# A change to a kernel

A Trainium2 kernel in raw Bass. Each change is traced through the code before it is run; then its result is given, and at the end why.

## The inputs

From the reference program:

~~~python
D_MODEL = 1024
BATCH = 1
SEQ = 1024
DEPTH = 1
DEC_BATCH = 1
DEC_SEQ = 64
PAST_LEN = 512
CHUNK = 64
CONV_W = 4
D_RNN = 1024
RG_BLOCKS = 8
RG_BW = D_RNN // RG_BLOCKS
RG_C = 8.0
D_ML = 2 * D_MODEL
H_ML = 8
DH_IN = D_ML // H_ML
DK = 128
DV = 256
D_FF = 4 * D_MODEL
EPS = 1e-6
IN_SIZES = (D_RNN, D_RNN, D_ML, D_ML, H_ML, H_ML, D_MODEL, D_MODEL)
D_IN_TOTAL = 2 * D_RNN + 2 * D_ML + 2 * H_ML + 2 * D_MODEL
kernel_name = 'hawk_mlstm_parallel_streaming_step'
~~~

The reference program's inputs, by name, type and shape:

~~~text
x_prompt: float32 [1, 1024, 1024]
x_sample: float32 [1, 64, 1024]
state_rglru_conv: float32 [1, 1, 3, 1024]
state_rglru_h: float32 [1, 1, 1024]
state_mlstm_conv: float32 [1, 1, 3, 2048]
state_mlstm_C: float32 [1, 1, 8, 256, 128]
state_mlstm_n: float32 [1, 1, 8, 128]
state_mlstm_m: float32 [1, 1, 8]
norm_mix: float32 [1, 1024]
w_in: float32 [1, 1024, 8208]
b_if: float32 [1, 16]
conv_rglru_w: float32 [1, 4, 1024]
conv_rglru_b: float32 [1, 1024]
rglru_wa: float32 [1, 8, 128, 128]
rglru_ba: float32 [1, 1024]
rglru_wx: float32 [1, 8, 128, 128]
rglru_bx: float32 [1, 1024]
rglru_lambda: float32 [1, 1024]
conv_mlstm_w: float32 [1, 4, 2048]
conv_mlstm_b: float32 [1, 2048]
mlstm_wq: float32 [1, 8, 256, 128]
mlstm_wk: float32 [1, 8, 256, 128]
mlstm_wv: float32 [1, 8, 256, 256]
w_branch_a: float32 [1, 1024, 1024]
w_branch_b: float32 [1, 2048, 1024]
w_out: float32 [1, 1024, 1024]
norm_mlp: float32 [1, 1024]
w_mlp_up: float32 [1, 1024, 4096]
w_mlp_down: float32 [1, 4096, 1024]
norm_final: float32 [1024]
~~~

## The kernel

This version passes the check below. Parts that the changes do not touch are left out, as marked.

~~~python
from contextlib import ExitStack
import numpy as np
import concourse.bass as bass
from concourse import mybir
F32 = mybir.dt.float32
F32R = mybir.dt.float32r
ACT = mybir.ActivationFunctionType
ALU = mybir.AluOpType
P = 128
D_MODEL = 1024
SEQ = 1024
DEC_SEQ = 64
CONV_W = 4
TAIL = CONV_W - 1
HEADS = 8
DK = 128
DV = 256
D_RNN = 1024
D_ML = HEADS * DV
D_FF = 4 * D_MODEL
EPS = 1e-6
RG_C = 8.0
KB = D_MODEL // P
GAP = 4
SAMPLE0 = SEQ + GAP
CARRY = SAMPLE0 - 1
COLS = SAMPLE0 + DEC_SEQ
TILES = 3
TW = COLS // TILES
BANK = 512
CH = 128
NCH = SEQ // CH + 1
KEY0 = [CH * c for c in range(NCH - 1)] + [COLS - CH]
COL0 = [CH * c for c in range(NCH - 1)] + [SAMPLE0]
VW = DV + 1
CLEN = [CH] * (NCH - 1) + [DEC_SEQ]
CHUNK = 512
W_RG = 0
W_GATES = W_RG + 5 * KB
W_AO = W_GATES + 2
W_X0 = W_AO + 4 * KB
W_HEAD = W_X0 + 4
PER_HEAD = 14
W_GB = W_HEAD + PER_HEAD * HEADS - 4
W_OUT = W_GB + 2 * KB
W_MLP = W_OUT + 2 * KB
GROUPS = D_FF // D_MODEL
W_END = W_MLP + 32 * GROUPS
A_RG, B_RG = 1, 1
A_G = A_RG + 2 * KB
B_G = B_RG + 2 * KB
A_AO, B_AO = A_G + 1, B_G
A_X0, B_X0 = A_AO + KB, B_AO + KB
A_HD, B_HD = A_X0 + 1, B_X0 + 1
A_GB, B_GB = A_HD + 8 * HEADS - 1, B_HD + 8 * HEADS - 1
A_WO, B_WO = A_GB + 4, B_GB + 4
A_ML, B_ML = A_WO + 4, B_WO + 4
A_N2 = A_ML + 4
A_N3 = A_ML + 8 * GROUPS + 1
S_ID = 0
S_MASK = 128
S_MASK8 = 256
S_RG = 320
S_ML = S_RG + 8 * 13
S_GAIN = S_ML + 16 * 8
S_N0 = S_GAIN + 24
S_BIF = S_N0 + 8
S_M0 = S_BIF + 1
S_COLS = S_M0 + 1
XC, R, I, TH, G, SQ, H, GG = range(8)
IG, LF, EM, FF, MASK, MM, AR, EE = range(8)
ROWS_DVE, ROWS_ACT = 18, 7
FREE = 1
GELU_C = 0.044715
GELU_K = 0.7978845608028654
def build(nc, x_t, small_d, rowmask_d, w_d, c0_d, rows_d, mixa_d, y_d, conv_d, hlast_d, c_d, n_d, m_d):
    outer = ExitStack()
    sb_in = lambda st, name, shape, dt=F32: st.enter_context(nc.sbuf_tensor(name, shape, dt))
    sb = lambda name, shape, dt=F32: sb_in(outer, name, shape, dt)
    sem = lambda name: outer.enter_context(nc.semaphore(name))
    ps = outer.enter_context(nc.psum_tensor("ps", [P, 8, BANK], F32))
    slot_a, slot_b = ps[:, 0:3, 0:TW], ps[:, 3:6, 0:TW]
    slots = [slot_a, slot_b]
    u_hi = sb("u_hi", [P, KB, COLS], F32R)
    u_lo = sb("u_lo", [P, KB, COLS], F32R)
    acc = sb("acc", [P, KB, COLS])
    w_raw = sb("w_raw", [P, 2, CHUNK])
    w_hi = sb("w_hi", [P, 2, CHUNK], F32R)
    w_lo = sb("w_lo", [P, 2, CHUNK], F32R)
    small = sb("small", [P, S_COLS])
    ones = sb("ones", [P, P])
    eps_c = sb("eps_c", [P, 1])
    warm = sb("warm", [P, 1])
    rstd = sb("rstd", [P, COLS])
    cso = sb("cso", [P, 24, 6])
    hso = sb("hso", [P, KB, 2])
    nso = sb("nso", [P, HEADS, 2])
    mso = sb("mso", [HEADS, 2])
    with ExitStack() as st:
        p0 = sb_in(st, "p0", [P, 4, COLS])
    with ExitStack() as st:
        ya_hi = sb_in(st, "ya_hi", [P, KB, COLS], F32R)
        ya_lo = sb_in(st, "ya_lo", [P, KB, COLS], F32R)
        rpre = sb_in(st, "rpre", [P, COLS + TAIL])
        rx_hi = sb_in(st, "rx_hi", [P, COLS], F32R)
        rx_lo = sb_in(st, "rx_lo", [P, COLS], F32R)
        c8 = sb_in(st, "c8", [P, 8, KB])
        rp = sb_in(st, "rp", [P, 13])
        rc8 = sb_in(st, "rc8", [P, 1])
        rcol = sb_in(st, "rcol", [P, NCH])
    with ExitStack() as st:
        yb_hi = sb_in(st, "yb_hi", [P, 2, COLS], F32R)
        yb_lo = sb_in(st, "yb_lo", [P, 2, COLS], F32R)
        xm_hi = sb_in(st, "xm_hi", [P, 2, COLS], F32R)
        xm_lo = sb_in(st, "xm_lo", [P, 2, COLS], F32R)
        preq = sb_in(st, "preq", [P, COLS + TAIL])
        vt = sb_in(st, "vt", [P, NCH * VW])
        bc = sb_in(st, "bc", [P, 3, COLS])
        cst = sb_in(st, "cst", [P, 2, VW])
        csm = sb_in(st, "csm", [P, VW])
        kt = sb_in(st, "kt", [P, 2, P])
        sw = sb_in(st, "sw", [P, 2, P])
        zw = sb_in(st, "zw", [P, 2, P])
        bp = sb_in(st, "bp", [P, 2, 8])
        ecol = sb_in(st, "ecol", [P, 2, NCH, HEADS])
        hcol = sb_in(st, "hcol", [P, 2, NCH])
# ... lines 127 to 136 left out
    vt3 = vt[:].rearrange("p (c v) -> p c v", v=VW)
    conv1, conv2 = vt[:, 0:COLS], vt[:, COLS:2 * COLS]
    s_small, s_rowmask, s_raw0, s_raw1 = sem("small_in"), sem("rowmask_in"), sem("raw0_in"), sem("raw1_in")
    s_raw = [s_raw0, s_raw1]
    s_x = [sem(f"x_in{j}") for j in range(KB)]
    s_whi, s_wlo = sem("chunk_hi"), sem("chunk_split")
    s_chunk = sem("chunk_multiplied")
    s_drA, s_drB = sem("slot_a_drained"), sem("slot_b_drained")
    s_dr = [s_drA, s_drB]
    s_va, s_k_mm, s_r_mm, s_bb = sem("v_first_mm"), sem("k_mm"), sem("r_mm"), sem("branch_b_even_mm")
    s_out = sem("stored")
    s_const, s_const_dve = sem("constants_set"), sem("pads_zeroed")
    r_cs, r_hs, m_cs2, m_dec = sem("rg_tails"), sem("rg_h_out"), sem("ml_tails"), sem("ml_decays")
    s_sq, s_ssum, s_norm, s_std, s_rstd, s_nhi, s_nlo = [sem(n) for n in (
        "squared", "squares_summed", "norm_mm", "std", "rstd", "normed_hi", "normed_lo")]
    n_diag, n_bc, n_out = sem("rstd_diagonals"), sem("rstd_broadcast_mm"), sem("rstd_out")
    s_sp, s_spv = sem("softplus_act"), sem("softplus_dve")
    (r_pre, r_tap0, r_g, r_xhi, r_sq, r_th, r_tg, r_a, r_gain, r_yhi) = [sem("rg_" + n) for n in (
        "pre", "tap0", "g", "x_hi", "sq", "th", "tg", "a", "gain", "y_hi")]
    (r_rp, r_pad, r_conv, r_xlo, r_inner, r_ix, r_a2, r_p, r_b, r_fix, r_scan, r_gg, r_y, r_ylo) = [
        sem("rg_" + n) for n in ("params", "pads", "conv", "x_lo", "inner", "ix", "a2", "p", "b", "carry",
                                 "scan", "gg", "y", "y_lo")]
    w_pre, w_act, w_dve, w_tr, w_col, w_colz, w_st = [sem("rows_" + n) for n in (
        "pre", "act", "dve", "transposed", "cols", "cols_zeroed", "stored")]
    ao_sig, ao_st = sem("ga_sigmoid"), sem("mix_a_stored")
    (m_xhi, m_tap0, m_sig, m_chi, m_v, m_e, m_kt, m_zs, m_yhi) = [sem("ml_" + n) for n in (
        "x_hi", "tap0", "sig", "c_hi", "v", "e", "kt", "zs", "y_hi")]
    (m_bp, m_pad, m_xlo, m_conv, m_silu, m_clo, m_hcol, m_mask, m_qw, m_sw, m_c, m_rec, m_hn, m_y, m_ylo,
     m_cs, m_no) = [sem("ml_" + n) for n in (
         "params", "pads", "x_lo", "conv", "silu", "c_lo", "head_cols", "masked", "qw", "scores_w", "state", "rec",
         "h", "y", "y_lo", "sample_n", "n_out")]
    m_s_mm, m_u_mm, m_o_mm = sem("scores_mm"), sem("state_mm"), sem("h_mm")
    m_one, m_z, m_oe = sem("ml_v_ones"), sem("ml_z"), sem("ml_o_out")
# ... lines 170 to 181 left out
    def as3(ap):
        return ap.rearrange("p (a b) -> p a b", a=TILES)
    def blk(t, n):
        if isinstance(n, int):
            return t[:, n, :]
        return t[:, bass.ds(n, 1), :].rearrange("p a c -> p (a c)")
    def gain(n):
        return small[:, S_GAIN + n:S_GAIN + n + 1]
    def gain2(n):
        if isinstance(n, int):
            return small[:, S_GAIN + KB + n:S_GAIN + KB + n + 1]
        return small[:, bass.ds(n + S_GAIN + KB, 1)]
    def a_up(g, half):
        return (A_ML if isinstance(g, int) and g == 0 else A_ML + 1, B_ML)[half] + 8 * g
    def loop(eng, n, body):
        with eng.Fori(0, n) as i:
            body(i)
# ... lines 199 to 205 left out
        def more(i):
            for c in range(2):
                src = w_d[bass.ds(sp.snap(2 * i + 2 + c), 1)].rearrange("a p m -> p (a m)")
                sp.wait_ge(s_wlo, 2 * i + c + 1)
                sp.dma_start(w_raw[:, c, :], src).then_inc(s_raw[c], 16)
# ... lines 211 to 226 left out
    def _(pool):
        nc.gpsimd.memset(ones[:], 1.0).then_inc(s_const, 1)
        nc.gpsimd.memset(eps_c[:], EPS).then_inc(s_const, 1)
        one = ones[:, 0:1].broadcast_to([P, CHUNK])
        pool.wait_ge(s_const, 1)
        def split(c, j, first):
            pool.wait_ge(s_raw[c], 16 * j + 16)
            if not first:
                pool.wait_ge(s_chunk, 2 * j + c - 1)
            nc.gpsimd.tensor_tensor(w_hi[:, c, :], w_raw[:, c, :], one, ALU.mult).then_inc(s_whi, 1)
            pool.wait_ge(s_whi, 2 * j + c + 1)
            nc.gpsimd.tensor_tensor(w_lo[:, c, :], w_raw[:, c, :], w_hi[:, c, :].bitcast(F32),
                                    ALU.subtract).then_inc(s_wlo, 1)
        split(0, 0, True)
        split(1, 0, True)
        def both(i):
            split(0, i + 1, False)
            split(1, i + 1, False)
        loop(pool, W_END // 2 - 1, both)
    @block.tensor
    def _(pe):
        def product(slot, blocks, rhs_hi, rhs_lo, before=None, done=None):
            last_k = len(blocks) - 1
            for k, (chunk, ws, off, last) in enumerate(blocks):
                if chunk is not None:
                    pe.wait_ge(s_wlo, chunk + 1)
                if before is not None:
                    before(k)
                hi, lo = w_hi[:, ws, off:off + P], w_lo[:, ws, off:off + P]
                for n, (w, r) in enumerate(((hi, rhs_hi), (hi, rhs_lo), (lo, rhs_hi))):
                    for t in range(TILES):
                        mm = nc.tensor.matmul(slots[slot][:, t, :], w, r(k)[:, t * TW:(t + 1) * TW],
                                              start=(k == 0 and n == 0), stop=(k == last_k and n == 2))
                if last:
                    mm.then_inc(s_chunk, 1)
                elif k == last_k and done is not None:
                    mm.then_inc(done, 1)
        def full(chunk):
            return [(chunk + k // 4 if k % 4 == 0 else None, k // 4, (k % 4) * P, k % 4 == 3) for k in range(KB)]
        def full_odd(chunk):
            return [(c, 1 - ws, off, last) for c, ws, off, last in full(chunk)]
        U = (lambda k: u_hi[:, k, :], lambda k: u_lo[:, k, :])
        def norm_sum(src, wait):
            wait()
            for t in range(TILES):
                mm = nc.tensor.matmul(slot_a[:, t, :], ones[:], src[:, t * TW:(t + 1) * TW], start=True, stop=True)
            mm.then_inc(s_norm, 1)
        def first_norm():
            pe.wait_ge(s_const, 2)
            pe.wait_ge(s_ssum, KB)
            for c in range(NCH):
                mm = nc.tensor.matmul(ps[:, 6, c:c + 1], p0[:, 2, KEY0[c]:KEY0[c] + CH], ones[:, 0:1],
                                      start=True, stop=True)
            mm.then_inc(s_norm, 1)
        def broadcast(t):
            pe.wait_ge(n_diag, 2)
            if t == 2:
                pe.wait_ge(n_out, 1)
            nc.tensor.matmul(ps[:, 6 + t % 2, 0:TW], ones[:], p0[:, 3, t * TW:(t + 1) * TW],
                             start=True, stop=True).then_inc(n_bc, 1)
        def rg(i, first=False):
            for half in range(2):
                start = first and half == 0
                c = W_RG + 10 * i + 5 * half
                pick = full_odd if half else full
                a0, b0 = A_RG + 4 * i + 2 * half, B_RG + 4 * i + 2 * half
                pe.wait_ge(s_drA, a0)
                product(0, pick(c), *U, before=(lambda k: pe.wait_ge(s_nlo, k + 1)) if start else None)
                pe.wait_ge(s_drB, b0)
                if start:
                    first_norm()
                product(1, pick(c + 2), *U, before=(lambda k: broadcast(k - 2) if 2 <= k < 5 else None)
                        if start else None)
                x = (lambda k: rx_hi[:], lambda k: rx_lo[:])
                pe.wait_ge(s_drA, a0 + 1)
                pe.wait_ge(r_xlo, 2 * i + half + 1)
                product(0, [(c + 4, half, 0, False)], *x, done=s_r_mm)
                pe.wait_ge(s_drB, b0 + 1)
                product(1, [(None, half, P, True)], *x)
        rg(0, True)
        with pe.Fori(1, KB // 2) as i:
            rg(i)
        pe.wait_ge(s_drA, A_G)
        product(0, full(W_GATES), *U)
        def ao(n):
            pe.wait_ge(s_drB, B_AO + n)
            product(1, full(W_AO + 4 * n), *U)
            pe.wait_ge(s_drA, A_AO + n)
            product(0, full(W_AO + 4 * n + 2), lambda k: ya_hi[:, k, :], lambda k: ya_lo[:, k, :],
                    before=lambda k: pe.wait_ge(r_ylo, k + 1 + FREE))
        loop(pe, KB, ao)
        pe.wait_ge(w_dve, ROWS_DVE)
        pe.wait_ge(w_act, ROWS_ACT)
        for r, row in enumerate((EE, MASK)):
            for c in range(NCH):
                o = (r * NCH + c) * HEADS
                mm = nc.tensor.transpose(ps[:, 6, o:o + HEADS], acc[0:HEADS, row, KEY0[c]:KEY0[c] + CH],
                                         small[0:HEADS, S_ID:S_ID + HEADS])
        mm.then_inc(w_tr, 1)
        def xm(chunk, a, b):
            pe.wait_ge(s_drA, a)
            product(0, full(chunk), *U)
            pe.wait_ge(s_drB, b)
            product(1, full(chunk + 2), *U)
        xm(W_X0, A_X0, B_X0)
        pe.wait_ge(w_colz, 1)
        def head(h, last):
            c0, a0, b0 = W_HEAD + PER_HEAD * h, A_HD + 8 * h, B_HD + 8 * h
            C = (lambda k: xc_hi[:, k, :], lambda k: xc_lo[:, k, :])
            pe.wait_ge(s_drA, a0)
            product(0, [(c0, 0, 0, False), (None, 0, P, False)], *C,
                    before=lambda k: pe.wait_ge(m_clo, 2 * h + k + 1), done=s_k_mm)
            pe.wait_ge(s_drB, b0)
            product(1, [(None, 0, 2 * P, False), (None, 0, 3 * P, True)], *C)
            pe.wait_ge(s_wlo, c0 + 2)
            pe.wait_ge(s_drA, a0 + 1)
            for c in range(NCH):
# ... lines 344 to 352 left out
                if c == 5:
                    mm.then_inc(s_va, 1)
            mm.then_inc(s_chunk, 1)
            def scores(c):
                if c == 0:
                    pe.wait_ge(s_drB, b0 + 1)
                    pe.wait_ge(s_drA, a0 + 2)
                k0, t0, n = KEY0[c], COL0[c], CLEN[c]
                nc.tensor.matmul(ps[:, 6 + c % 2, 0:n], kz[:, k0:k0 + CH], preq[:, t0:t0 + n], start=True, stop=True)
                nc.tensor.transpose(ps[:, 2 + 3 * (c % 2), 0:P], kz[:, k0:k0 + CH],
                                    small[:, S_ID:S_ID + P]).then_inc(m_s_mm, 1)
# ... lines 364 to 407 left out
            Y = (lambda k: yb_hi[:, k, :], lambda k: yb_lo[:, k, :])
            for m in range(KB):
                ws, off = (m // 2) % 2, (m % 2) * 2 * P
                first = c1 + m // 2 if m % 2 == 0 else None
                pe.wait_ge(s_dr[m % 2], (b1 if m % 2 else a1) + m // 2)
                product(m % 2, [(first, ws, off, False), (None, ws, off + P, m % 2 == 1)], *Y,
                        before=lambda k: pe.wait_ge(m_ylo, 2 * h + k + 1), done=s_bb)
        loop(pe, HEADS - 1, lambda h: head(h, False))
        head(HEADS - 1, True)
        def gb(i):
            for half in range(2):
                pe.wait_ge(s_dr[half], (A_GB, B_GB)[half] + i)
                product(half, full(W_GB + 4 * i + 2 * half), *U)
        loop(pe, KB // 2, gb)
        A = (lambda k: act_hi[:, k, :], lambda k: act_lo[:, k, :])
        def wo(i):
            for half in range(2):
                pe.wait_ge(s_dr[half], (A_WO, B_WO)[half] + i)
                product(half, full(W_OUT + 4 * i + 2 * half), *A, before=lambda k: pe.wait_ge(g_lo, k + 1))
        loop(pe, KB // 2, wo)
        def up(g, a):
            def pair(i):
                for half in range(2):
                    pe.wait_ge(s_dr[half], (a, B_ML)[half] + 8 * g + i)
                    product(half, full(W_MLP + 32 * g + 4 * i + 2 * half), *U,
                            before=lambda k: pe.wait_ge(s_nlo, KB + k + 1))
            loop(pe, KB // 2, pair)
        def down(g):
            def pair(i):
                for half in range(2):
                    pe.wait_ge(s_dr[half], (A_ML + 1, B_ML)[half] + 8 * g + 4 + i)
                    product(half, full(W_MLP + 32 * g + 16 + 4 * i + 2 * half), *A,
                            before=lambda k: pe.wait_ge(h_lo, 8 * g + k + 1 + FREE))
            loop(pe, KB // 2, pair)
        def n2():
            pe.wait_ge(s_drA, A_N2)
            pe.wait_ge(o_ssum, KB)
        def group(g):
            up(g, A_ML + 1)
            down(g)
# ... lines 448 to 452 left out
        def n3():
            pe.wait_ge(s_drA, A_N3)
            pe.wait_ge(f_ssum, KB)
        norm_sum(tmp[:, 1, :], n3)
    @block.scalar
    def _(act):
        def a(out, in_, f, inc, **kw):
            nc.scalar.activation(out, in_, f, **kw).then_inc(inc, 1)
        act.sem_inc(s_drA, 1)
        act.sem_inc(s_drB, 1)
        act.sem_inc(ao_st, 16)
        act.sem_inc(m_cout, 16)
        act.wait_ge(s_const, 2)
        act.wait_ge(s_small, 16)
        act.wait_ge(s_spv, 1)
        a(c8[:, 2, :], c8[:, 1, :], ACT.Exp, s_sp, scale=-1.0)
        for j in range(KB):
            act.wait_ge(s_x[j], 16)
            a(u_hi[:, j, :], acc[:, j, :], ACT.Copy, s_nhi, scale=gain(j))
            if j >= 2:
                act.wait_ge(s_ssum, j - 1)
            a(p0[:, j % 2, :], acc[:, j, :], ACT.Square, s_sq)
        def std(n, dst):
            act.wait_ge(s_norm, n + 1)
            nc.scalar.activation(as3(dst), slot_a, ACT.Sqrt, scale=1.0 / D_MODEL, bias=eps_c[:, 0:1])\
                .then_inc(s_drA, 1)
        act.wait_ge(s_norm, 1)
        a(rcol[:], ps[:, 6, 0:NCH], ACT.Sqrt, s_std, scale=1.0 / D_MODEL, bias=eps_c[:, 0:1])
        for t in range(TILES):
            act.wait_ge(n_bc, t + 1)
            a(rstd[:, t * TW:(t + 1) * TW], ps[:, 6 + t % 2, 0:TW], ACT.Copy, n_out)
        def convolve(n):
            act.wait_ge(r_pad, n + 1)
            a(acc[:, XC, :], rpre[:, 0:COLS], ACT.Identity, r_tap0, scale=rp[:, 0:1], bias=rp[:, 4:5])
        def x_hi(n):
            act.wait_ge(r_conv, TAIL * n + TAIL)
            a(rx_hi[:], acc[:, XC, :], ACT.Copy, r_xhi)
        def gates_out(n):
            act.wait_ge(s_r_mm, n + 1)
            nc.scalar.activation(as3(acc[:, R, :]), slot_a, ACT.Sigmoid, bias=rp[:, 5:6]).then_inc(s_drA, 1)
            act.wait_ge(s_chunk, W_RG + 5 * n + 5)
            nc.scalar.activation(as3(acc[:, I, :]), slot_b, ACT.Sigmoid, bias=rp[:, 6:7]).then_inc(s_drB, 1)
        def y_hi(n):
            act.wait_ge(r_y, n + 1)
            a(blk(ya_hi, n), acc[:, GG, :], ACT.Copy, r_yhi)
        def rg(n, last):
            act.wait_ge(s_drB, B_RG + 2 * n + 1)
            a(acc[:, SQ, :], acc[:, G, :], ACT.Square, r_sq)
            act.wait_ge(s_drA, A_RG + 2 * n + 2)
            a(acc[:, TH, :], acc[:, R, :], ACT.Tanh, r_th, scale=rc8[:, 0:1])
            act.wait_ge(r_inner, n + 1)
            a(acc[:, SQ, :], acc[:, SQ, :], ACT.Tanh, r_tg, scale=GELU_C * GELU_K)
            act.wait_ge(r_th, n + 1)
            a(acc[:, R, :], acc[:, R, :], ACT.Exp, r_a, scale=rc8[:, 0:1])
            if not last:
                act.wait_ge(r_ix, n + 1)
                convolve(n + 1)
            act.wait_ge(r_p, n + 1)
            a(acc[:, TH, :], acc[:, TH, :], ACT.Sqrt, r_gain, scale=-1.0)
            if not last:
                x_hi(n + 1)
                nc.scalar.activation(warm[:], eps_c[:], ACT.Sigmoid).then_inc(s_warm, 1)
                act.wait_ge(r_scan, n + 1)
                gates_out(n + 1)
            y_hi(n)
# ... lines 518 to 526 left out
        a(row(IG), row(IG), ACT.Identity, w_act, bias=small[0:HEADS, S_BIF:S_BIF + 1])
        act.wait_ge(s_drA, A_AO)
        a(row(LF), acc[32:32 + HEADS, LF, :], ACT.Identity, w_act, bias=small[32:32 + HEADS, S_BIF:S_BIF + 1])
        def ao(n):
            act.wait_ge(s_drB, B_AO + n + 1)
            a(rpre[:, 0:COLS], rpre[:, 0:COLS], ACT.Sigmoid, ao_sig)
            dst = mixa_d[bass.ds(n, 1)].rearrange("a p c -> p (a c)")
            act.wait_ge(s_drA, A_AO + n + 1)
            act.dma_start(dst, rpre[:, 0:COLS]).then_inc(ao_st, 16)
        act.wait_ge(w_dve, 1)
        a(row(EM), row(EM), ACT.Exp, w_act, scale=-1.0)
        act.wait_ge(w_act, 3)
        a(row(EM), row(EM), ACT.Ln, w_act, bias=ones[0:HEADS, 0:1])
        ao(0)
        act.wait_ge(w_dve, 7)
        a(row(EM), row(MM), ACT.Exp, w_act, scale=-1.0)
# ... lines 543 to 551 left out
        def xm(h):
            for cb in range(2):
                act.wait_ge(m_pad, 4 * h + 2 * cb + 2)
                a(xm_hi[:, cb, :], preq[:, TAIL:], ACT.Copy, m_xhi)
                if cb:
                    act.wait_ge(m_clo, 2 * h + 1)
                a(conv1, preq[:, 0:COLS], ACT.Identity, m_tap0, scale=bp[:, cb, 0:1], bias=bp[:, cb, 4:5])
                act.wait_ge(m_conv, TAIL * (2 * h + cb) + TAIL)
                a(conv2, conv1, ACT.Sigmoid, m_sig)
                act.wait_ge(m_silu, 2 * h + cb + 1)
                a(xc_hi[:, cb, :], conv1, ACT.Copy, m_chi)
        def load_head(h):
            one = bass.ds(h, 1)
            src = rows_d[one].rearrange("a r c -> a (r c)")
            act.dma_start(bc[:, 0:2, :].rearrange("p r c -> p (r c)"),
                          src[:, 0:2 * COLS].broadcast_to([P, 2 * COLS])).then_inc(m_bc, 16)
            act.dma_start(csm[:, 0:DV], c0_d[one].rearrange("a p v -> p (a v)")).then_inc(m_c0, 16)
        act.wait_ge(s_chunk, W_X0 + 2)
        act.wait_ge(w_st, 48)
        act.wait_ge(ao_st, 16 * KB + 16)
# ... lines 572 to 574 left out
        def head(h, last):
# ... lines 576 to 578 left out
            nc.scalar.activation(as3(kz), slot_a, ACT.Copy).then_inc(s_drA, 1)
            act.wait_ge(s_chunk, c0 + 1)
            nc.scalar.activation(as3(preq[:, 0:COLS]), slot_b, ACT.Copy, scale=float(DK) ** -0.5)\
                .then_inc(s_drB, 1)
# ... lines 583 to 589 left out
            nc.scalar.activation(vt3[:, 0:6, 0:DV], half_v(0, 6), ACT.Copy).then_inc(s_drA, 1)
            act.wait_ge(s_chunk, c0 + 2)
            nc.scalar.activation(vt3[:, 6:NCH, 0:DV], half_v(3, NCH - 6), ACT.Copy).then_inc(s_drB, 1)
            def keys(c):
                act.wait_ge(m_s_mm, NCH * h + c + 1)
                if c >= 2:
                    act.wait_ge(m_u_mm, NCH * h + c - 1)
                a(kt[:, c % 2, :], ps[:, 2 + 3 * (c % 2), 0:P], ACT.Copy, m_kt, scale=hcol[:, 1, c:c + 1])
# ... lines 598 to 627 left out
        def load(dram, n, dst, inc):
            act.dma_start(dst, dram[bass.ds(n, 1)].rearrange("a p c -> p (a c)")).then_inc(inc, 16)
        for half in range(2):
            load(mixa_d, half, tmp[:, 2 + half, :], g_in[half])
        def gb(i, last):
            for half in range(2):
                n = 2 * i + half
                act.wait_ge(s_dr[half], (A_GB, B_GB)[half] + i + 1)
                a(tmp[:, half, :], tmp[:, half, :], ACT.Sigmoid, g_sig)
                act.wait_ge(g_mix, n + 1)
                a(blk(act_hi, n), tmp[:, half, :], ACT.Copy, g_hi)
                if not last:
                    load(mixa_d, n + 2, tmp[:, 2 + half, :], g_in[half])
# ... lines 641 to 645 left out
        def wo(i, last):
            for half in range(2):
                n = 2 * i + half
                act.wait_ge(s_dr[half], (A_WO, B_WO)[half] + i + 1)
                a(blk(u_hi, n), blk(acc, n), ACT.Identity, s_nhi, scale=gain2(n))
                a(tmp[:, 2, :], blk(acc, n), ACT.Square, o_sq)
                if not last:
                    load(x_t, n + 2, tmp[:, half, :], o_in[half])
        loop(act, KB // 2 - 1, lambda i: wo(i, False))
        wo(KB // 2 - 1, True)
        def up(g):
            def pair(i):
                for half in range(2):
                    j = 8 * g + 2 * i + half
                    act.wait_ge(s_chunk, W_MLP + 32 * g + 4 * i + 2 * half + 2)
                    act.wait_ge(h_s, j - 1 + 2 * FREE)
                    nc.scalar.activation(as3(tmp[:, half, :]), slots[half], ACT.Relu).then_inc(s_dr[half], 1)
                    act.wait_ge(s_dr[half], a_up(g, half) + i + 1)
                    a(blk(act_hi, 2 * i + half), tmp[:, half, :], ACT.Square, h_hi)
            loop(act, KB // 2, pair)
        up(0)
        act.wait_ge(s_norm, 2)
        nc.scalar.activation(as3(tmp[:, 3, :]), slot_a, ACT.Identity, scale=1.0 / D_MODEL, bias=eps_c[:, 0:1])\
            .then_inc(s_drA, 1)
        with act.Fori(1, GROUPS) as g:
            up(g)
        def final(i):
            for half in range(2):
                n = 2 * i + half
                act.wait_ge(h_acc, KB * (GROUPS - 1) + n + 1 + FREE)
                a(tmp[:, 0, :], blk(acc, n), ACT.Square, f_sq)
        loop(act, KB // 2, final)
        std(2, tmp[:, 3, :])
    @block.vector
    def _(dve):
        V = nc.vector
        def stt(out, in0, scalar, in1, op0, op1, inc):
            V.scalar_tensor_tensor(out, in0, scalar, in1, op0, op1).then_inc(inc, 1)
        def tt(out, in0, in1, op, inc):
            V.tensor_tensor(out, in0, in1, op).then_inc(inc, 1)
# ... lines 686 to 688 left out
        dve.sem_inc(h_acc, FREE)
        V.memset(rpre[:, 0:TAIL], 0.0).then_inc(s_const_dve, 1)
        dve.wait_ge(s_small, 16)
        lam = small[:, S_RG + 7:S_RG + 13 * KB:13]
        c = [c8[:, j, :] for j in range(8)]
        steps = [
            lambda: V.scalar_tensor_tensor(c[1], lam, -1.0, lam, ALU.mult, ALU.max),
            lambda: V.tensor_scalar(c[3], c[2], 2.0, None, ALU.add),
            lambda: V.reciprocal(c[4], c[3]),
            lambda: V.tensor_tensor(c[5], c[2], c[4], ALU.mult),
            lambda: V.tensor_tensor(c[6], c[5], c[5], ALU.mult),
            lambda: V.tensor_scalar(c[7], c[6], 1.0 / 15, None, ALU.mult),
        ] + [
            (lambda k=k: V.scalar_tensor_tensor(c[7], c[7], 1.0 / k, c[6], ALU.add, ALU.mult))
            for k in (13, 11, 9, 7, 5, 3)
        ] + [
            lambda: V.scalar_tensor_tensor(c[3], c[7], 1.0, c[5], ALU.add, ALU.mult),
            lambda: V.tensor_tensor(c[4], c[1], lam, ALU.subtract),
            lambda: V.tensor_scalar(c[4], c[4], -RG_C / 2, None, ALU.mult),
            lambda: V.scalar_tensor_tensor(c[0], c[3], -2 * RG_C, c[4], ALU.mult, ALU.add),
        ]
        steps[0]().then_inc(s_spv, 1)
        def rest(slot, dst, inc):
            tt(as3(dst), slot, as3(rstd[:]), ALU.mult, inc)
        for j in range(KB):
            dve.wait_ge(s_nhi, j + 1)
            stt(u_lo[:, j, :], acc[:, j, :], gain(j), u_hi[:, j, :].bitcast(F32), ALU.mult, ALU.subtract, s_nlo)
            dve.wait_ge(s_sq, j + 1)
            if j == 0:
                V.tensor_copy(p0[:, 2, :], p0[:, 0, :]).then_inc(s_ssum, 1)
            else:
                dve.wait_ge(s_ssum, j)
                tt(p0[:, 2, :], p0[:, 2, :], p0[:, j % 2, :], ALU.add, s_ssum)
        dve.wait_ge(s_std, 1)
        V.reciprocal(rcol[:], rcol[:]).then_inc(s_rstd, 1)
        dve.wait_ge(s_rstd, 1)
        ident = small[:, S_ID:S_ID + P]
        full_w, rest_w = NCH - 1, COLS - SEQ
        tt(p0[:, 3, 0:SEQ].rearrange("p (c t) -> p c t", t=CH),
           ident.rearrange("p (a t) -> p a t", a=1).broadcast_to([P, full_w, CH]),
           rcol[:, 0:full_w].rearrange("p (c a) -> p c a", a=1).broadcast_to([P, full_w, CH]), ALU.mult, n_diag)
        V.tensor_scalar(p0[:, 3, SEQ:], ident[:, CH - rest_w:], rcol[:, NCH - 1:NCH], None, ALU.mult)\
            .then_inc(n_diag, 1)
        dve.wait_ge(s_sp, 1)
        for k, step in enumerate(steps[1:]):
            dve.wait_ge(s_spv, k + 1)
            step().then_inc(s_spv, 1)
        dve.wait_ge(s_spv, len(steps))
        dve.wait_ge(s_const_dve, 1)
        dve.wait_ge(n_out, TILES)
        def tails(pre, n, inc):
            o = cso[:, bass.ds(n, 1), :].rearrange("p a s -> p (a s)")
            V.tensor_copy(o[:, 0:TAIL], pre[:, SEQ:SEQ + TAIL]).then_inc(inc, 1)
            V.tensor_copy(o[:, TAIL:], pre[:, COLS:COLS + TAIL]).then_inc(inc, 1)
        def convolve(n):
            V.tensor_copy(rp[:], small[:, bass.ds(13 * n + S_RG, 13)]).then_inc(r_rp, 1)
            V.tensor_copy(rc8[:], c8[:, 0, bass.ds(n, 1)]).then_inc(r_rp, 1)
            dve.wait_ge(s_chunk, W_RG + 5 * n + 2)
            rest(slot_a, rpre[:, TAIL:], s_drA)
            dve.wait_ge(r_rp, 2 * n + 2)
            dve.wait_ge(s_drA, A_RG + 2 * n + 1)
            V.tensor_copy(rpre[:, SAMPLE0:SAMPLE0 + TAIL], rp[:, 8:8 + TAIL]).then_inc(r_pad, 1)
            tails(rpre, n, r_cs)
            for k in range(1, CONV_W):
                dve.wait_ge(r_tap0, n + 1)
                if k > 1:
                    dve.wait_ge(r_conv, TAIL * n + k - 1)
                stt(acc[:, XC, :], rpre[:, k:k + COLS], rp[:, k:k + 1], acc[:, XC, :], ALU.mult, ALU.add, r_conv)
        def gr_out(n):
            dve.wait_ge(s_chunk, W_RG + 5 * n + 4)
            rest(slot_b, acc[:, G, :], s_drB)
        def x_lo(n):
            dve.wait_ge(r_xhi, n + 1)
            dve.wait_ge(r_conv, TAIL * n + TAIL)
            tt(rx_lo[:], acc[:, XC, :], rx_hi[:].bitcast(F32), ALU.subtract, r_xlo)
        def inner(n):
            dve.wait_ge(r_sq, n + 1)
            stt(acc[:, SQ, :], acc[:, SQ, :], 1.0 / GELU_C, acc[:, G, :], ALU.add, ALU.mult, r_inner)
        def ix(n):
            dve.wait_ge(s_drB, B_RG + 2 * n + 2)
            tt(acc[:, I, :], acc[:, I, :], acc[:, XC, :], ALU.mult, r_ix)
        def rg(n, last):
            inner(n)
            dve.wait_ge(r_tg, n + 1)
            dve.wait_ge(r_ylo, n + FREE)
            stt(acc[:, GG, :], acc[:, SQ, :], 1.0, acc[:, G, :], ALU.add, ALU.mult, r_gg)
            dve.wait_ge(r_a, n + 1)
            tt(acc[:, H, :], acc[:, R, :], acc[:, R, :], ALU.mult, r_a2)
            dve.wait_ge(r_a2, n + 1)
            stt(acc[:, TH, :], acc[:, H, :], 1.0, acc[:, TH, :], ALU.add, ALU.mult, r_p)
            if not last:
                convolve(n + 1)
            dve.wait_ge(r_gain, n + 1)
            dve.wait_ge(r_ix, n + 1)
            tt(acc[:, I, :], acc[:, I, :], acc[:, TH, :], ALU.mult, r_b)
            dve.wait_ge(r_b, n + 1)
            V.memset(acc[:, R, CARRY:CARRY + 1], 0.0).then_inc(r_fix, 1)
            V.tensor_copy(acc[:, I, CARRY:CARRY + 1], h0(n)).then_inc(r_fix, 1)
            if not last:
                x_lo(n + 1)
            dve.wait_ge(r_fix, 2 * n + 2)
            V.tensor_tensor_scan(acc[:, H, :], acc[:, R, :], acc[:, I, :], 0.0, ALU.mult, ALU.add)\
                .then_inc(r_scan, 1)
            if not last:
                gr_out(n + 1)
            dve.wait_ge(r_scan, n + 1)
            o = hso[:, bass.ds(n, 1), :].rearrange("p a s -> p (a s)")
            V.tensor_copy(o[:, 0:1], acc[:, H, SEQ - 1:SEQ]).then_inc(r_hs, 1)
            V.tensor_copy(o[:, 1:2], acc[:, H, COLS - 1:COLS]).then_inc(r_hs, 1)
            dve.wait_ge(r_gg, n + 1)
            stt(acc[:, GG, :], acc[:, GG, :], 0.5, acc[:, H, :], ALU.mult, ALU.mult, r_y)
            if not last:
                ix(n + 1)
            dve.wait_ge(r_y, n + 1)
            dve.wait_ge(r_yhi, n + 1)
            tt(blk(ya_lo, n), acc[:, GG, :], blk(ya_hi, n).bitcast(F32), ALU.subtract, r_ylo)
# ... lines 805 to 814 left out
        def ends(j, first, n):
            e = acc[0:HEADS, j, first:first + CH * n].rearrange("p (c t) -> p c t", t=CH)[:, :, CH - 1:CH]
            return e.broadcast_to([HEADS, n, CH])
# ... lines 818 to 838 left out
        assert len(row_steps) == ROWS_DVE
        dve.wait_ge(s_chunk, W_GATES + 2)
        dve.wait_ge(r_yhi, KB)
        tt(as3(row(IG)), slot_a[0:HEADS], as3(rstd[0:HEADS]), ALU.mult, w_pre)
        tt(as3(acc[32:32 + HEADS, LF, :]), slot_a[32:32 + HEADS], as3(rstd[32:32 + HEADS]), ALU.mult, s_drA)
        dve.wait_ge(w_act, 2)
        def some_rows(first, end):
            for k in range(first, end):
                if k:
                    dve.wait_ge(w_dve, k)
                if k == 1:
                    dve.wait_ge(w_act, 4)
                if k == 2:
                    dve.wait_ge(s_rowmask, 16)
                row_steps[k]().then_inc(w_dve, 1)
        def ao(n):
            dve.wait_ge(s_chunk, W_AO + 4 * n + 2)
            dve.wait_ge(ao_st, 16 * n + 16)
            rest(slot_b, rpre[:, 0:COLS], s_drB)
            dve.wait_ge(ao_sig, n + 1)
            dve.wait_ge(s_chunk, W_AO + 4 * n + 4)
            o = as3(rpre[:, 0:COLS])
            tt(o, slot_a, o, ALU.mult, s_drA)
        some_rows(0, 7)
        ao(0)
        some_rows(7, ROWS_DVE)
        with dve.Fori(1, KB) as n:
            ao(n)
        dve.wait_ge(w_tr, 1)
        V.tensor_copy(ecol[:].rearrange("p r c h -> p (r c h)"), ps[:, 6, 0:2 * NCH * HEADS]).then_inc(w_col, 1)
        dve.wait_ge(w_col, 1)
        V.memset(ecol[0:CH - DEC_SEQ, 1, NCH - 1, :], 0.0).then_inc(w_colz, 1)
        dve.wait_ge(w_st, 48)
        V.memset(acc[:], 0.0).then_inc(s_zero, 1)
        dve.wait_ge(w_colz, 1)
        dve.wait_ge(s_zero, 1)
        def xm(h, chunk, drained, between=lambda step: None):
            V.tensor_copy(bp[:].rearrange("p a b -> p (a b)"), small[:, bass.ds(16 * h + S_ML, 16)])\
                .then_inc(m_bp, 1)
            dve.wait_ge(m_bp, h + 1)
            for cb in range(2):
                other = between if cb else (lambda step: None)
                dve.wait_ge(s_chunk, chunk + 2 * cb + 2)
                rest(slots[cb], preq[:, TAIL:], s_dr[cb])
                dve.wait_ge(s_dr[cb], drained[cb])
                V.tensor_copy(preq[:, SAMPLE0:SAMPLE0 + TAIL], bp[:, cb, 5:5 + TAIL]).then_inc(m_pad, 1)
                V.memset(preq[:, 0:TAIL], 0.0).then_inc(m_pad, 1)
                tails(preq, 2 * h + cb + KB, m_cs2)
                dve.wait_ge(m_xhi, 2 * h + cb + 1)
                tt(xm_lo[:, cb, :], preq[:, TAIL:], xm_hi[:, cb, :].bitcast(F32), ALU.subtract, m_xlo)
                other(0)
                for k in range(1, CONV_W):
                    dve.wait_ge(m_tap0, 2 * h + cb + 1)
                    if k > 1:
                        dve.wait_ge(m_conv, TAIL * (2 * h + cb) + k - 1)
                    stt(conv1, preq[:, k:k + COLS], bp[:, cb, k:k + 1], conv1, ALU.mult, ALU.add, m_conv)
                    if k == 2:
                        other(1)
                other(2)
                dve.wait_ge(m_sig, 2 * h + cb + 1)
                tt(conv1, conv1, conv2, ALU.mult, m_silu)
                other(3)
                dve.wait_ge(m_chi, 2 * h + cb + 1)
                dve.wait_ge(m_silu, 2 * h + cb + 1)
                tt(xc_lo[:, cb, :], conv1, xc_hi[:, cb, :].bitcast(F32), ALU.subtract, m_clo)
        xm(0, W_X0, (A_HD, B_HD))
        def head(h, last):
            c0, a0, b0 = W_HEAD + PER_HEAD * h, A_HD + 8 * h, B_HD + 8 * h
            V.tensor_copy(hcol[:].rearrange("p r c -> p (r c)"),
                          ecol[:, :, :, bass.ds(h, 1)].rearrange("p r c a -> p (r c a)")).then_inc(m_hcol, 1)
            V.tensor_copy(csm[:, DV:], small[:, bass.ds(h + S_N0, 1)]).then_inc(m_cs, 1)
            dve.wait_ge(m_clo, 2 * h + 2)
            V.memset(vt3[:, :, DV:], 1.0).then_inc(m_one, 1)
            dve.wait_ge(m_bc, 16 * h + 16)
            V.tensor_copy(dec[:, 0:NCH - 1], bc[:, 1, CH - 1:SEQ:CH]).then_inc(m_dec, 1)
            V.tensor_copy(dec[:, NCH - 1:], bc[:, 1, COLS - 1:COLS]).then_inc(m_dec, 1)
            dve.wait_ge(m_hcol, h + 1)
            for c in range(NCH):
                t, n = slice(COL0[c], COL0[c] + CLEN[c]), CLEN[c]
                mask = small[:, S_MASK:S_MASK + n] if c < NCH - 1 else small[:, S_MASK8:S_MASK8 + n]
                stt(bc[:, 0, t], bc[:, 0, t], hcol[:, 0, c:c + 1], mask, ALU.add, ALU.add, m_mask)
            dve.wait_ge(s_drB, b0 + 1)
            dve.wait_ge(m_dec, 2 * h + 2)
            tt(bc[:, 1, :], bc[:, 1, :], preq[:, 0:COLS], ALU.mult, m_qw)
            def weigh(c):
                t0, n = COL0[c], CLEN[c]
                dve.wait_ge(m_s_mm, NCH * h + c + 1)
                dve.wait_ge(m_e, 2 * h + 2)
                if c >= 2:
                    dve.wait_ge(m_o_mm, NCH * h + c - 1)
                tt(sw[:, c % 2, 0:n], ps[:, 6 + c % 2, 0:n], bc[:, 0, t0:t0 + n], ALU.mult, m_sw)
            weigh(0)
            weigh(1)
# ... lines 932 to 972 left out
            dve.wait_ge(m_hn, h + 1)
            dve.wait_ge(s_chunk, c0 + 4)
            rest(slot_a, kz, s_drA)
            dve.wait_ge(s_chunk, c0 + 6)
            rest(slot_b, preq[:, 0:COLS], s_drB)
            dve.wait_ge(m_zs, 2 * h + 1)
            tt(bc[:, 0, :], bc[:, 0, :], kz, ALU.mult, m_y)
            dve.wait_ge(m_zs, 2 * h + 2)
            tt(bc[:, 1, :], bc[:, 1, :], preq[:, 0:COLS], ALU.mult, m_y)
            for cb in range(2):
                dve.wait_ge(m_y, 2 * h + cb + 1)
                dve.wait_ge(m_yhi, 2 * h + cb + 1)
                tt(yb_lo[:, cb, :], bc[:, cb, :], yb_hi[:, cb, :].bitcast(F32), ALU.subtract, m_ylo)
            cy = c0 + (6 if last else 10)
            def add(m):
                if m % 2 == 0:
                    dve.wait_ge(s_bb, 4 * h + m // 2 + 1)
                else:
                    dve.wait_ge(s_chunk, cy + m // 2 + 1)
                tt(as3(acc[:, m, :]), slots[m % 2], as3(acc[:, m, :]), ALU.add, s_dr[m % 2])
            done = 0
            if not last:
                done = 4
                xm(h + 1, c0 + 6, (a0 + 4, b0 + 4), add)
            for m in range(done, KB):
                add(m)
        loop(dve, HEADS - 1, lambda h: head(h, False))
        head(HEADS - 1, True)
        dve.wait_ge(s_drA, A_GB)
        dve.wait_ge(s_drB, B_GB)
        def gb(i):
            for half in range(2):
                n = 2 * i + half
                dve.wait_ge(s_chunk, W_GB + 2 * n + 2)
                rest(slots[half], tmp[:, half, :], s_dr[half])
                dve.wait_ge(g_sig, n + 1)
                tt(tmp[:, half, :], tmp[:, half, :], blk(acc, n), ALU.mult, g_t)
                dve.wait_ge(g_t, n + 1)
                dve.wait_ge(g_in[half], 16 * i + 16)
                tt(tmp[:, half, :], tmp[:, half, :], tmp[:, 2 + half, :], ALU.add, g_mix)
                dve.wait_ge(g_mix, n + 1)
                dve.wait_ge(g_hi, n + 1)
# ... lines 1015 to 1018 left out
        def wo(i):
            for half in range(2):
                n = 2 * i + half
                dve.wait_ge(s_chunk, W_OUT + 2 * n + 2)
                dve.wait_ge(o_in[half], 16 * i + 16)
                tt(as3(blk(acc, n)), slots[half], as3(tmp[:, half, :]), ALU.add, s_dr[half])
                dve.wait_ge(s_dr[half], (A_WO, B_WO)[half] + i + 1)
                dve.wait_ge(s_nhi, KB + n + 1)
                stt(blk(u_lo, n), blk(acc, n), gain2(n), blk(u_hi, n).bitcast(F32), ALU.mult, ALU.subtract, s_nlo)
                dve.wait_ge(o_sq, n + 1)
                tt(tmp[:, 3, :], tmp[:, 3, :], tmp[:, 2, :], ALU.add, o_ssum)
                dve.wait_ge(o_ssum, n + 1)
        loop(dve, KB // 2, wo)
        def up(g):
            def pair(i):
                dve.wait_ge(h_acc, KB * g + FREE)
                for half in range(2):
                    j = 8 * g + 2 * i + half
                    dve.wait_ge(s_dr[half], a_up(g, half) + i + 1)
                    dve.wait_ge(h_lo, j + FREE)
                    tt(tmp[:, 2, :], tmp[:, half, :], tmp[:, half, :], ALU.mult, h_s)
                    dve.wait_ge(h_s, j + 1 + 2 * FREE)
                    dve.wait_ge(h_hi, j + 1)
                    tt(blk(act_lo, 2 * i + half), tmp[:, 2, :],
                       blk(act_hi, 2 * i + half).bitcast(F32), ALU.subtract, h_lo)
            loop(dve, KB // 2, pair)
        def down(g, last=False):
            def pair(i):
                dve.wait_ge(h_lo, 8 * g + 8 + FREE)
                for half in range(2):
                    n = 2 * i + half
                    dve.wait_ge(s_chunk, W_MLP + 32 * g + 16 + 2 * n + 2)
                    dve.wait_ge(h_acc, KB * g + n + FREE)
                    tt(as3(tmp[:, 2, :]), slots[half], as3(tmp[:, 3, :]), ALU.mult, s_dr[half])
                    dve.wait_ge(s_dr[half], (A_ML + 1, B_ML)[half] + 8 * g + 4 + i + 1)
                    tt(blk(acc, n), blk(acc, n), tmp[:, 2, :], ALU.add, h_acc)
                    if last:
# ... lines 1056 to 1078 left out
def kernel(**inputs):
# ... lines 1080 to 1087 left out
    def tiles(w):
        k, m = w.shape
        t = w.reshape(k // (4 * P), 4, P, m // P, P).transpose(3, 0, 2, 1, 4)
        return t.reshape(m // P, k // (4 * P), P, CHUNK)
# ... lines 1092 to 1157 left out
    given = {k: nc.dram_tensor("in_" + k, v.shape, F32, kind="ExternalInput").ap() for k, v in arrays.items()}
    made = {k: nc.dram_tensor("out_" + k, s, F32, kind=kind).ap() for k, s, kind in (
# ... lines 1160 to 1181 left out
~~~

## The check

Each version is built for the chip and then run in the instruction-level simulator with its race detector on. The run must end, and the outputs must be finite and agree with the reference within bounds. A version can fail by a data race, a semaphore race, a deadlock, NaN or inf, wrong values, a read of memory that it has not written, or a refusal by the build. The simulator fills memory that was never written with NaN and refuses most reads of bytes that still belong to an earlier tile. The race detector takes semaphore waits and drains, with what follows from them, as order. Queue order serves between TensorE's matmuls and transposes, except in the row-tile case below; on another engine it does not order a compute instruction's write after an earlier compute instruction's read, whatever the distance. It also counts as data races, when nothing orders them, two engines on one PSUM bank and 32-partition quadrant, reads included; two matmuls from different row tiles of one tiling mode into one bank and quadrant; and two Pool instructions in which different Q7 cores both read or both write the same 16 partitions, the cores being counted from each operand's start partition. A wait on an engine's compute instruction covers its earlier compute instructions. Most reads of SBUF or PSUM bytes last written under another tensor's name are refused, padding included.

## Change 1, to the kernel above

~~~diff
--- before.py
+++ after.py
@@ -97,7 +97,7 @@
     nso = sb("nso", [P, HEADS, 2])
     mso = sb("mso", [HEADS, 2])
     with ExitStack() as st:
-        p0 = sb_in(st, "p0", [P, 4, COLS])
+        p0 = sb_in(st, "p0", [P, 3, COLS])
     with ExitStack() as st:
         ya_hi = sb_in(st, "ya_hi", [P, KB, COLS], F32R)
         ya_lo = sb_in(st, "ya_lo", [P, KB, COLS], F32R)
@@ -108,6 +108,7 @@
         rp = sb_in(st, "rp", [P, 13])
         rc8 = sb_in(st, "rc8", [P, 1])
         rcol = sb_in(st, "rcol", [P, NCH])
+        nsum = sb_in(st, "nsum", [P, 8 * NCH])
     with ExitStack() as st:
         yb_hi = sb_in(st, "yb_hi", [P, 2, COLS], F32R)
         yb_lo = sb_in(st, "yb_lo", [P, 2, COLS], F32R)
@@ -149,7 +150,7 @@
     r_cs, r_hs, m_cs2, m_dec = sem("rg_tails"), sem("rg_h_out"), sem("ml_tails"), sem("ml_decays")
     s_sq, s_ssum, s_norm, s_std, s_rstd, s_nhi, s_nlo = [sem(n) for n in (
         "squared", "squares_summed", "norm_mm", "std", "rstd", "normed_hi", "normed_lo")]
-    n_diag, n_bc, n_out = sem("rstd_diagonals"), sem("rstd_broadcast_mm"), sem("rstd_out")
+    n_sum, n_diag, n_bc, n_out = sem("square_sums_added"), sem("rstd_diagonals"), sem("rstd_broadcast_mm"), sem("rstd_out")
     s_sp, s_spv = sem("softplus_act"), sem("softplus_dve")
     (r_pre, r_tap0, r_g, r_xhi, r_sq, r_th, r_tg, r_a, r_gain, r_yhi) = [sem("rg_" + n) for n in (
         "pre", "tap0", "g", "x_hi", "sq", "th", "tg", "a", "gain", "y_hi")]
@@ -271,18 +272,19 @@
             for t in range(TILES):
                 mm = nc.tensor.matmul(slot_a[:, t, :], ones[:], src[:, t * TW:(t + 1) * TW], start=True, stop=True)
             mm.then_inc(s_norm, 1)
-        def first_norm():
+        def first_norm(j):
             pe.wait_ge(s_const, 2)
-            pe.wait_ge(s_ssum, KB)
+            pe.wait_ge(s_sq, j + 1)
             for c in range(NCH):
-                mm = nc.tensor.matmul(ps[:, 6, c:c + 1], p0[:, 2, KEY0[c]:KEY0[c] + CH], ones[:, 0:1],
+                o = NCH * j + c
+                mm = nc.tensor.matmul(ps[:, 6, o:o + 1], p0[:, j % 2, KEY0[c]:KEY0[c] + CH], ones[:, 0:1],
                                       start=True, stop=True)
-            mm.then_inc(s_norm, 1)
+            mm.then_inc(s_ssum, 1)
         def broadcast(t):
             pe.wait_ge(n_diag, 2)
             if t == 2:
                 pe.wait_ge(n_out, 1)
-            nc.tensor.matmul(ps[:, 6 + t % 2, 0:TW], ones[:], p0[:, 3, t * TW:(t + 1) * TW],
+            nc.tensor.matmul(ps[:, 6 + t % 2, 0:TW], ones[:], p0[:, 2, t * TW:(t + 1) * TW],
                              start=True, stop=True).then_inc(n_bc, 1)
         def rg(i, first=False):
             for half in range(2):
@@ -291,10 +293,14 @@
                 pick = full_odd if half else full
                 a0, b0 = A_RG + 4 * i + 2 * half, B_RG + 4 * i + 2 * half
                 pe.wait_ge(s_drA, a0)
-                product(0, pick(c), *U, before=(lambda k: pe.wait_ge(s_nlo, k + 1)) if start else None)
+                def ready(k):
+                    if k:
+                        first_norm(k - 1)
+                    pe.wait_ge(s_nlo, k + 1)
+                product(0, pick(c), *U, before=ready if start else None)
                 pe.wait_ge(s_drB, b0)
                 if start:
-                    first_norm()
+                    first_norm(KB - 1)
                 product(1, pick(c + 2), *U, before=(lambda k: broadcast(k - 2) if 2 <= k < 5 else None)
                         if start else None)
                 x = (lambda k: rx_hi[:], lambda k: rx_lo[:])
@@ -473,11 +479,11 @@
                 act.wait_ge(s_ssum, j - 1)
             a(p0[:, j % 2, :], acc[:, j, :], ACT.Square, s_sq)
         def std(n, dst):
-            act.wait_ge(s_norm, n + 1)
+            act.wait_ge(s_norm, n)
             nc.scalar.activation(as3(dst), slot_a, ACT.Sqrt, scale=1.0 / D_MODEL, bias=eps_c[:, 0:1])\
                 .then_inc(s_drA, 1)
-        act.wait_ge(s_norm, 1)
-        a(rcol[:], ps[:, 6, 0:NCH], ACT.Sqrt, s_std, scale=1.0 / D_MODEL, bias=eps_c[:, 0:1])
+        act.wait_ge(n_sum, 4)
+        a(rcol[:], rcol[:], ACT.Sqrt, s_std, scale=1.0 / D_MODEL, bias=eps_c[:, 0:1])
         for t in range(TILES):
             act.wait_ge(n_bc, t + 1)
             a(rstd[:, t * TW:(t + 1) * TW], ps[:, 6 + t % 2, 0:TW], ACT.Copy, n_out)
@@ -713,21 +719,23 @@
         for j in range(KB):
             dve.wait_ge(s_nhi, j + 1)
             stt(u_lo[:, j, :], acc[:, j, :], gain(j), u_hi[:, j, :].bitcast(F32), ALU.mult, ALU.subtract, s_nlo)
-            dve.wait_ge(s_sq, j + 1)
-            if j == 0:
-                V.tensor_copy(p0[:, 2, :], p0[:, 0, :]).then_inc(s_ssum, 1)
-            else:
-                dve.wait_ge(s_ssum, j)
-                tt(p0[:, 2, :], p0[:, 2, :], p0[:, j % 2, :], ALU.add, s_ssum)
+        dve.wait_ge(s_ssum, KB)
+        V.tensor_copy(nsum[:], ps[:, 6, 0:8 * NCH]).then_inc(n_sum, 1)
+        dve.wait_ge(n_sum, 1)
+        tt(nsum[:, 0:4 * NCH], nsum[:, 0:4 * NCH], nsum[:, 4 * NCH:], ALU.add, n_sum)
+        dve.wait_ge(n_sum, 2)
+        tt(nsum[:, 0:2 * NCH], nsum[:, 0:2 * NCH], nsum[:, 2 * NCH:4 * NCH], ALU.add, n_sum)
+        dve.wait_ge(n_sum, 3)
+        tt(rcol[:], nsum[:, 0:NCH], nsum[:, NCH:2 * NCH], ALU.add, n_sum)
         dve.wait_ge(s_std, 1)
         V.reciprocal(rcol[:], rcol[:]).then_inc(s_rstd, 1)
         dve.wait_ge(s_rstd, 1)
         ident = small[:, S_ID:S_ID + P]
         full_w, rest_w = NCH - 1, COLS - SEQ
-        tt(p0[:, 3, 0:SEQ].rearrange("p (c t) -> p c t", t=CH),
+        tt(p0[:, 2, 0:SEQ].rearrange("p (c t) -> p c t", t=CH),
            ident.rearrange("p (a t) -> p a t", a=1).broadcast_to([P, full_w, CH]),
            rcol[:, 0:full_w].rearrange("p (c a) -> p c a", a=1).broadcast_to([P, full_w, CH]), ALU.mult, n_diag)
-        V.tensor_scalar(p0[:, 3, SEQ:], ident[:, CH - rest_w:], rcol[:, NCH - 1:NCH], None, ALU.mult)\
+        V.tensor_scalar(p0[:, 2, SEQ:], ident[:, CH - rest_w:], rcol[:, NCH - 1:NCH], None, ALU.mult)\
             .then_inc(n_diag, 1)
         dve.wait_ge(s_sp, 1)
         for k, step in enumerate(steps[1:]):
@@ -875,29 +883,33 @@
         def xm(h, chunk, drained, between=lambda step: None):
             V.tensor_copy(bp[:].rearrange("p a b -> p (a b)"), small[:, bass.ds(16 * h + S_ML, 16)])\
                 .then_inc(m_bp, 1)
+            def xm_out(cb):
+                dve.wait_ge(s_chunk, chunk + 2 * cb + 2)
+                rest(slots[cb], preq[:, TAIL:], s_dr[cb])
+            xm_out(0)
             dve.wait_ge(m_bp, h + 1)
             for cb in range(2):
                 other = between if cb else (lambda step: None)
-                dve.wait_ge(s_chunk, chunk + 2 * cb + 2)
-                rest(slots[cb], preq[:, TAIL:], s_dr[cb])
                 dve.wait_ge(s_dr[cb], drained[cb])
                 V.tensor_copy(preq[:, SAMPLE0:SAMPLE0 + TAIL], bp[:, cb, 5:5 + TAIL]).then_inc(m_pad, 1)
                 V.memset(preq[:, 0:TAIL], 0.0).then_inc(m_pad, 1)
                 tails(preq, 2 * h + cb + KB, m_cs2)
                 dve.wait_ge(m_xhi, 2 * h + cb + 1)
                 tt(xm_lo[:, cb, :], preq[:, TAIL:], xm_hi[:, cb, :].bitcast(F32), ALU.subtract, m_xlo)
-                other(0)
                 for k in range(1, CONV_W):
+                    other(k - 1)
                     dve.wait_ge(m_tap0, 2 * h + cb + 1)
                     if k > 1:
                         dve.wait_ge(m_conv, TAIL * (2 * h + cb) + k - 1)
                     stt(conv1, preq[:, k:k + COLS], bp[:, cb, k:k + 1], conv1, ALU.mult, ALU.add, m_conv)
-                    if k == 2:
-                        other(1)
-                other(2)
+                other(3)
                 dve.wait_ge(m_sig, 2 * h + cb + 1)
                 tt(conv1, conv1, conv2, ALU.mult, m_silu)
-                other(3)
+                if cb == 0:
+                    dve.wait_ge(m_conv, TAIL * (2 * h + 1))
+                    dve.wait_ge(m_xlo, 2 * h + 1)
+                    xm_out(1)
+                other(4)
                 dve.wait_ge(m_chi, 2 * h + cb + 1)
                 dve.wait_ge(m_silu, 2 * h + cb + 1)
                 tt(xc_lo[:, cb, :], conv1, xc_hi[:, cb, :].bitcast(F32), ALU.subtract, m_clo)
@@ -992,7 +1004,7 @@
                 tt(as3(acc[:, m, :]), slots[m % 2], as3(acc[:, m, :]), ALU.add, s_dr[m % 2])
             done = 0
             if not last:
-                done = 4
+                done = 5
                 xm(h + 1, c0 + 6, (a0 + 4, b0 + 4), add)
             for m in range(done, KB):
                 add(m)
~~~

### Trace

1. The diff, in order.
- `p0` shrinks from 4 blocks to 3, and `nsum` [P, 72] is added to the second SBUF stack.
- Semaphore `n_sum` is added.
- PE `first_norm(j)` reads `p0[:, j % 2]`, writes bank 6 columns 9j..9j+8, and increments `s_ssum` instead of `s_norm`. `broadcast` reads `p0[:, 2]`.
- PE `rg(0)` calls `first_norm(k - 1)` from `ready(k)` and `first_norm(KB - 1)` after the product.
- ACT `std` waits `s_norm` >= n instead of n+1. The first Sqrt works on `rcol` in place after `n_sum` 4.
- DVE loses the running sum of squares and gains a copy and three adds over `nsum`. Diagonals move to `p0[:, 2]`.
- DVE `xm`: `xm_out(0)` moves ahead of the `m_bp` wait, `xm_out(1)` goes into the cb = 0 trip, and `other` runs 0..4.
- DVE `head`: `done` goes from 4 to 5.

2. Space. COLS = 1092, so one block is 4368 bytes. Always live: u_hi/u_lo 69888, acc 34944, w_* 12288, small 586*4 = 2344, ones 512, eps_c and warm 8, rstd 4368, cso 576, hso 64, nso 64, mso 8, in all 125064. Second stack: ya 69888, rpre 4380, rx 8736, c8 256, rp 52, rc8 4, rcol 36, nsum 288, in all 83640. The sum is 208704 against about 208 KiB, leaving about 4,100. Some thirty tensors padded by at most 31 bytes each stay below that. Lines 127 to 136 are left out, but the printed sums fit.

3. Can the p0 ring be overwritten early? ACT at j = 2 waits `s_ssum` >= 1 before writing `p0[:, 0]`; that increment sits on the last matmul of `first_norm(0)`. At j = 7 it waits 6, which `first_norm(5)` gives, the reader of `p0[:, 1]`. PE matmuls complete in order, so the last one covers the nine. Closed.

4. Can the interleaving block itself? PE at k = 0 waits `s_nlo` 1. At k = 1 `first_norm(0)` waits `s_sq` 1, then `s_nlo` 2. ACT at j = 2 issues u_hi before its `s_ssum` 1 wait, and `first_norm(0)` needs only j = 0. At k = 7 `first_norm(6)` needs `s_sq` 7, whose Square needs `s_ssum` 5 from `first_norm(4)`, issued at k = 5. DVE now only makes `s_nlo` in this loop. The last call, j = 7, gives `s_ssum` 8. No cycle.

5. Bank 6. Each matmul has start=True on its own column and nothing accumulates there; the Trainium skill's PSUM page says that flag clears bits, not data, so earlier columns keep their sums. The products use banks 0 to 5. DVE's copy of `ps[:, 6, 0:72]` waits `s_ssum` 8, and PE's next bank 6 write is `broadcast(0)` after `n_diag` 2, later in DVE's chain. Each output is one fp32 column over M = 128, as before. Closed.

6. `nsum` and `rcol`. The copy writes all 72 columns before any read. The adds wait `n_sum` 1, 2, 3; halves 36, then 18, then 9 columns are disjoint inputs. Column c of `rcol` becomes the sum over j of 9j + c, the right sum. ACT's Sqrt waits `n_sum` 4 and DVE's reciprocal waits `s_std` 1. Closed.

7. Waits that went with the removed block. DVE no longer waits `s_sq`, so are ACT's Square reads of `acc` ordered before DVE later writes `acc`? `dve.wait_ge(s_std, 1)` is on an ACT instruction after all the Squares, so it covers them. In the other direction ACT's later `acc` writes follow `n_sum` 4, which covers DVE's u_lo reads. `p0[:, 2]` has no writer before the diagonals. The p0 bytes are reused by ya_hi only after ACT has waited `n_bc` 3. Closed.

8. `xm`. Does `xm_out(1)` overwrite `preq` while cb = 0 still reads it? Readers: ACT xm_hi (`m_xhi` waited), ACT tap 0 (`m_tap0` waited), DVE xm_lo (`m_xlo` 2h+1), three taps (`m_conv` 3(2h+1)), and `tails`, which precede xm_lo and are covered by its wait. `xm_out(0)` follows the `m_y` 2h+2 waits in `head`, which cover DVE's last `preq` read. ACT's cb = 1 reads wait `m_pad` 4h+4, made after `xm_out(1)`. Closed.

9. `xm_out(1)` needs `s_chunk` chunk+4: PE does both xm products without waiting for `m_clo`, so no cycle appears there. In cb = 1 the calls are add(0), add(1), add(2), add(3), add(4); `done = 5` continues with 5. add(4) waits `s_bb` 4h+3; PE's m = 4 product needs the slot A drain of add(2), issued earlier. `drained` is reached before any add. Closed.

10. Who else counts on `s_norm`? Printed increments: formerly `first_norm` once, and `norm_sum` once per call. The calls are the one with `n3`, printed, and the one with `n2`, whose call site is among lines 448 to 452, left out. The old `std(2)` waited 3, matching first norm, n2, n3. The new total is 2 and `std(2)` waits 2, consistent.

11. ACT has a second wait, untouched by the diff, after `up(0)`: `act.wait_ge(s_norm, 2)`, then the Identity from slot_a into `tmp[:, 3, :]` that increments `s_drA`. Formerly first norm plus n2 made 2. Now n2 makes only 1, so this wait needs n3.

12. Can n3 come without ACT passing? After `up(0)` the four slot A Relus bring `s_drA` to A_ML+4, the value `n2` waits for (`A_N2 = A_ML + 4`). Next on slot A, `down(0)` at i = 0, half 0 waits `A_ML + 1 + 0 + 4 + 0`, that is A_ML+5. The missing one is the Identity's own increment, behind the blocked ACT wait. PE is in order, so it never reaches `norm_sum(tmp[:, 1, :], n3)`. That call also waits `s_drA` at `A_N3` = A_ML+33 and `f_ssum` 8; the Relus of groups 1 to 3 all stand after ACT's wait. DVE's `down` waits on PE's chunks and cannot supply the drain either.

13. Could one of the left-out lines supply another `s_norm`? The old constants 2 and 3 leave exactly one norm between the first and n3, and the diff adds none. The cycle is ACT on `s_norm` 2, PE on `s_drA` A_ML+5.

14. Ranking. Ring reuse, bank 6, `rcol` and the `preq` overwrite all close, so no earlier race is forecast. The stale threshold on ACT blocks on every schedule once the MLP's first group is up. The forecast is a deadlock at the second norm.

Verdict before the run: it deadlocks (chance of passing: 2 in 100).

### Result

The version deadlocked.

~~~text
DeadlockException: Deadlock detected!
simulate(): machine quiescent with 8 timeline(s) still parked — deadlock:
  Core 0: ACT waits for PE, PE waits for ACT.
  The program has branches, so an instruction said to be still to come may never run.
  Core 0: ACT is stuck at I-4539 (Activation, kernel.py:674): norm_mm (Sem130) is 1 and must be >= 2. PE I-3927 (Matmult, kernel.py:273) would add 1, but comes 485 instructions after I-6143, where PE is stuck.
  Core 0: PE is stuck at I-6143 (FusedRegOps, just before kernel.py:259): slot_a_drained (Sem115) is 102 and must be >= 103. ACT I-4539 (Activation, kernel.py:674) would add 1, but ACT is stuck at it; 5 more instructions would add to it.
  Core 0: DVE is stuck at I-5785 (Reciprocal, kernel.py:1074): slot_a_drained (Sem115) is 102 and must be >= 103. ACT I-4539 (Activation, kernel.py:674) would add 1, but ACT is stuck at it; 5 more instructions would add to it.
  Core 0: SP is stuck at I-6122 (FusedRegOps, just before kernel.py:211): chunk_split (Sem113) is 236 and must be >= 237. PL I-151 (TensorTensor, kernel.py:239) adds 1 on each pass of its loop, and PL is stuck in that loop at I-147; 1 more instruction would add to it.
  Core 0: PL is stuck at I-147 (TensorTensor, kernel.py:237): chunk_multiplied (Sem114) is 234 and must be >= 235. PE I-3367 (Matmult, kernel.py:259) would add 1, but comes 37 instructions after I-6143, where PE is stuck; 11 more instructions would add to it.
~~~

## Trying a fix

Steps 11 and 12 found this. ACT I-4539 is the Identity after `up(0)`: norm_mm is 1, its wait asks 2, and PE is parked at slot_a_drained 102 of 103, which that Identity would add. The wait has to ask 1, the count after the norm of `n2`, as `std` was already lowered.

~~~diff
--- before.py
+++ after.py
@@ -671,5 +671,5 @@
             loop(act, KB // 2, pair)
         up(0)
-        act.wait_ge(s_norm, 2)
+        act.wait_ge(s_norm, 1)
         nc.scalar.activation(as3(tmp[:, 3, :]), slot_a, ACT.Identity, scale=1.0 / D_MODEL, bias=eps_c[:, 0:1])\
             .then_inc(s_drA, 1)
~~~

With `s_norm` raised only by the norms of `n2` and `n3`, 1 marks the second norm's sums in slot A and 2 the last one's, which `std(2)` awaits. The Identity then drains slot A and PE goes on to `down(0)`. No space or other count changes. The run already passed the first norm and every head, so what remains is a fault hidden in the MLP tail or in left-out lines, which the change does not touch. Chance of passing: 93 in 100.

The patched version passed the check.

The pass confirms the cause and the threshold of 1; the patched version was not run on a chip. The patch cures the fault, adds no order and gives up nothing of the change. Naming the norm of `n2` inferred a left-out call. The forecast says of the MLP tail "which the change does not touch": false, since the change lowered the `std` wait that `std(2)` uses there. The run shows no other place to mend.

## Why change 1 failed

Every `wait_ge` threshold has to be one that the increments that can precede it reach; the rule comes from the code and the message. Before the change, `mm.then_inc(s_norm, 1)` in `first_norm` counted toward ACT's wait after `up(0)`, so 2 meant that the second norm had ended.

The wait at 1 keeps that protection: `n3` waits for `s_drA` at `A_N3`, which needs this Identity's drain, so only the second norm can meet it. A chip would hang too (not run); the Trainium skill's page on debugging hangs names unsatisfiable semaphore waits as a cause.

The trace in hindsight. The forecast of a deadlock was right, and by the real cause; steps 11 and 12 decided it. Recounted: step 2's bytes, step 6's halves and step 12's `A_N3` of A_ML+33 hold.

Steps 10, 12 and 13 rested on left-out lines for the call with `n2` and inferred it from the old constants; the count of 1 in the message and the pass at that threshold agree with it. Step 12 named DVE's `down`; the message shows DVE held at a reciprocal whose line is not printed. The patched version's pass settles within the simulator the doubts closed in steps 3 to 9: ring reuse, bank 6 and `preq`.

To carry over. When a change moves an increment from one semaphore to another, list every wait on the old semaphore, on all engines, and recompute each threshold; here one of the two ACT waits after the first norm was lowered and the other was not.
